# A change to a kernel

A Trainium2 kernel in Tile. Each change is traced through the code before it is run; then its result is given, and at the end why.

## The inputs

From the reference program:

~~~python
D_MODEL = 1024
BATCH = 1
SEQ = 1024
DEPTH = 1
CHUNK = 64
D_MIX = D_MODEL
D_A = D_MIX // 2
D_B = D_MIX - D_A
A_HEADS = 4
A_HEAD_DIM = D_A // A_HEADS
SGU_BLOCK = 128
B_HEADS = 4
B_V_DIM = D_B // B_HEADS
B_QK_DIM = B_V_DIM // 2
D_QK = B_HEADS * B_QK_DIM
QK_CONV = 4
D_FF = 2816
FFN_CONV = 3
LN_EPS = 1e-5
DEEPNORM_ALPHA = (2 * DEPTH) ** 0.25
DEEPNORM_BETA = (8 * DEPTH) ** -0.25
D_IN = 2 * D_A + 2 * D_QK + 2 * D_B + 2 * B_HEADS
SPLITS = [D_A, 2 * D_A, 2 * D_A + 2 * D_QK, 2 * D_A + 2 * D_QK + D_B,
          2 * D_A + 2 * D_QK + 2 * D_B, 2 * D_A + 2 * D_QK + 2 * D_B + B_HEADS]
kernel_name = 'hybrid_sgu_mlstm_deepnorm_encoder'
_first_inputs = setup_inputs
_narrow_inputs = setup_inputs
~~~

The reference program's inputs, by name, type and shape:

~~~text
x: float32 [1, 1024, 1024]
w_in: float32 [1, 1024, 2568]
b_igate: float32 [1, 4]
b_fgate: float32 [1, 4]
qk_conv_w: float32 [1, 4, 512]
qk_conv_b: float32 [1, 512]
sgu_w: float32 [1, 4, 128, 128]
sgu_b: float32 [1, 4, 128]
sgu_ln_g: float32 [1, 4, 128]
sgu_ln_b: float32 [1, 4, 128]
mh_norm_g: float32 [1, 4, 128]
w_out: float32 [1, 1024, 1024]
ln1_g: float32 [1, 1024]
ln1_b: float32 [1, 1024]
ffn_w_up: float32 [1, 1024, 5632]
ffn_conv_w: float32 [1, 3, 2816]
ffn_conv_b: float32 [1, 2816]
ffn_w_down: float32 [1, 2816, 1024]
ln2_g: float32 [1, 1024]
ln2_b: float32 [1, 1024]
~~~

## The kernel

This version passes the check below.

~~~python
from contextlib import ExitStack
import concourse.bass as bass
import concourse.tile as tile
from concourse import mybir
from concourse._compat import with_exitstack
from concourse.masks import make_identity
F32 = mybir.dt.float32
F32R = mybir.dt.float32r
AF = mybir.ActivationFunctionType
ALU = mybir.AluOpType
PSUM = bass.MemoryType.PSUM
DRAM = bass.MemoryType.DRAM
P = 128
D = 1024
T = 1024
NT = T // P
NK = D // P
NF = 22
H = 4
DK = 64
DV = 128
EPS = 1e-5
ALPHA = 2.0 ** 0.25
KSCALE = DK ** -0.5
NSW = 5
NWARM = 8
NRAW = 4
SLOT = 1040
@with_exitstack
def hybrid_encoder_layer(ctx, tc, xT, x, w_qk, w_vg, w_au, w_av, w_o, w_out, w_up, w_down,
                         b_i, b_f, qk_cw, qk_cb, sgu_wT, sgu_b, sgu_g, sgu_be, mh_g,
                         ln1_g, ln1_b, ln2_g, ln2_b, f_cw, f_cb, out):
    nc = tc.nc
    pool = ctx.enter_context(tc.tile_pool(name="static", bufs=1))
    tmp = ctx.enter_context(tc.tile_pool(name="tmp", bufs=2))
    psum = ctx.enter_context(tc.tile_pool(name="psum", bufs=4, space=PSUM))
    dpool = ctx.enter_context(tc.tile_pool(name="dram", bufs=1, space=DRAM))
    XH = [pool.tile([P, NK, 512], F32R, name=f"XH{i}") for i in range(2)]
    XL = [pool.tile([P, NK, 512], F32R, name=f"XL{i}") for i in range(2)]
    WH = [pool.tile([P, SLOT], F32R, name=f"WH{i}") for i in range(NSW)]
    WL = [pool.tile([P, SLOT], F32R, name=f"WL{i}") for i in range(NSW)]
    RAW = [pool.tile([P, SLOT // 2], F32, name=f"RAW{i}") for i in range(NRAW)]
    ACC = [pool.tile([P, 1032 if i < 4 else 1024], F32, name=f"ACC{i}") for i in range(8)]
    QK, E = ACC[0:4], ACC[4:6]
    mctx = ExitStack()
    mix = mctx.enter_context(tc.tile_pool(name="mix", bufs=1))
    S = [mix.tile([P, 1032 if 2 <= i < 6 else 1024], F32, name=f"S{i}") for i in range(12)]
    J = [mix.tile([P, 1024], F32R, name=f"J{i}") for i in range(2)]
    U, V, Y, M, C = ACC[6:8] + S[0:2], S[2:6], S[6:8], [S[8], E[0]], S[9:12]
    def mmps(name="mm"):
        return psum.tile([P, 512], F32, name="mm")
    def smps():
        return psum.tile([P, 512], F32, name="sm")
    def split_hi(hi, src):
        nc.scalar.copy(hi, src)
    def split_lo(lo, src, hi):
        nc.vector.tensor_tensor(lo, src, hi.bitcast(F32), op=ALU.subtract)
    chunks = []
    def add(ap, n):
        chunks.append((ap, n))
        return len(chunks) - 1
    c_qk = [add(w_qk[j], 1024) for j in range(4)]
    c_vg = [add(w_vg[j], 1040) for j in range(4)]
    c_au = [add(w_au[j], 1024) for j in range(4)]
    c_av = [add(w_av[j], 1024) for j in range(4)]
    c_oA = [add(w_out[k * P:(k + 1) * P, :], 1024) for k in range(4)]
    c_o = [add(w_o[j], 1024) for j in range(4)]
    c_oB = [add(w_out[k * P:(k + 1) * P, :], 1024) for k in range(4, 8)]
    groups = [[2 * g, 2 * g + 1] for g in range(9)] + [[18, 19, 20, 21]]
    events = []
    for f in range(NF):
        events.append(("up", f))
        for g in groups:
            if g[-1] + 1 == f or (f == NF - 1 and g[-1] == f):
                events.append(("down", g))
    c_up, c_dn = {}, {}
    for kind, v in events:
        if kind == "up":
            c_up[v] = (add(w_up[v, 0], 1024), add(w_up[v, 1], 1024))
        else:
            for f in v:
                c_dn[f] = add(w_down[f * P:(f + 1) * P, :], 1024)
    nraw = 0
    def load_part(n, lo, hi, first=False):
        nonlocal nraw
        raw = RAW[nraw % NRAW][:, 0:hi - lo]
        nraw += 1
        h, l = WH[n % NSW][:, lo:hi], WL[n % NSW][:, lo:hi]
        if first:
            load_x(0, 0, U)
            for a, b in ((0, P), (P, hi - lo)):
                nc.sync.dma_start(raw[:, a:b], chunks[n][0][:, lo + a:lo + b])
                split_hi(h[:, a:b], raw[:, a:b])
                split_lo(l[:, a:b], raw[:, a:b], h[:, a:b])
            return
        nc.sync.dma_start(raw, chunks[n][0][:, lo:hi])
        if n < 4:
            split_hi(h, raw)
            split_lo(l, raw, h)
            return
        with tc.high_priority():
            split_hi(h, raw)
            split_lo(l, raw, h)
    def load(n):
        if n < len(chunks):
            cols = chunks[n][1]
            load_part(n, 0, cols // 2)
            load_part(n, cols // 2, cols)
    def done(n):
        load(n + NSW)
    def wv(n, a):
        return (WH[n % NSW][:, 0:chunks[n][1]].rearrange("p (a b) -> p a b", a=a),
                WL[n % NSW][:, 0:chunks[n][1]].rearrange("p (a b) -> p a b", a=a))
    nc.vector.memset(ACC[5][:, 0:P], 0.0)
    warm = smps()
    for _ in range(NWARM):
        nc.tensor.matmul(warm[:, 0:P], ACC[5][:, 0:P], ACC[5][:, 0:P], start=True, stop=True)
    def load_x(k, hf, stage):
        raw = stage[k // 2][:, (k % 2) * 512:(k % 2) * 512 + 512]
        nc.sync.dma_start(raw, xT[k * P:(k + 1) * P, hf * 512:(hf + 1) * 512])
        if k == 0 and hf == 0:
            nc.vector.tensor_copy(XH[hf][:, k, :], raw)
        else:
            split_hi(XH[hf][:, k, :], raw)
        split_lo(XL[hf][:, k, :], raw, XH[hf][:, k, :])
    for k in range(NK):
        o = (k % 2) * 512
        load_part(c_qk[k // 2], o, o + 512, k == 0)
        if k > 0:
            load_x(k, 0, U)
    for k in range(NK):
        load_x(k, 1, V)
    for n in range(4, NSW):
        load(n)
    ident = pool.tile([P, P], F32, name="ident")
    make_identity(nc, ident)
    negh = pool.tile([P, H], F32, name="negh")
    nc.gpsimd.memset(negh, -0.5)
    qkcw = pool.tile([P, 16], F32, name="qkcw")
    nc.sync.dma_start(qkcw, qk_cw)
    qkcb = pool.tile([P, 4], F32, name="qkcb")
    nc.sync.dma_start(qkcb, qk_cb)
    gbias = pool.tile([P, 2, H], F32, name="gbias")
    nc.sync.dma_start(gbias[:, 0, :], b_i.partition_broadcast(P))
    nc.sync.dma_start(gbias[:, 1, :], b_f.partition_broadcast(P))
    mhg = pool.tile([P, 512], F32, name="mhg")
    nc.sync.dma_start(mhg, mh_g.partition_broadcast(P))
    swT = C[0][:, 0:512].rearrange("p (h i) -> p h i", h=H)
    nc.sync.dma_start(C[0][:, 0:512], sgu_wT)
    nc.gpsimd.memset(swT[64:128, :, 0:64], 0.0)
    sbb = C[0][:, 512:1024]
    nc.sync.dma_start(sbb, sgu_b.partition_broadcast(P))
    sg = C[1][:, 0:512]
    nc.sync.dma_start(sg, sgu_g.partition_broadcast(P))
    sbe = C[1][:, 512:1024]
    nc.sync.dma_start(sbe, sgu_be.partition_broadcast(P))
    pow_ins = []
    def rstd_of(var, n):
        ve = tmp.tile([P, n], F32, name=f"ve{n}")
        nc.vector.tensor_scalar(ve, var, EPS, None, op0=ALU.add)
        rs = tmp.tile([P, n], F32, name=f"rs{n}")
        pow_ins.append(nc.gpsimd.tensor_tensor(rs, ve, negh[:, 0:n], op=ALU.pow))
        return rs
    for f in range(4):
        nc.gpsimd.memset(QK[f][:, 0:3], 0.0)
    def mm3(ps, lh, ll, rh, rl, first, last):
        nc.tensor.matmul(ps, lh, rh, start=first, stop=False)
        nc.tensor.matmul(ps, lh, rl, start=False, stop=False)
        nc.tensor.matmul(ps, ll, rh, start=False, stop=last)
    ps4 = [mmps() for _ in range(4)]
    for k in range(NK):
        wh, wl = wv(c_qk[k // 2], 2)
        for f in range(4):
            fs = slice(f * P, (f + 1) * P)
            mm3(ps4[f], wh[:, k % 2, fs], wl[:, k % 2, fs], XH[0][:, k, :], XL[0][:, k, :], k == 0, k == NK - 1)
    for f in range(4):
        nc.scalar.copy(QK[f][:, 3:515], ps4[f])
    for f in range(4):
        fs = slice(f * P, (f + 1) * P)
        ps = mmps()
        for k in range(NK):
            wh, wl = wv(c_qk[k // 2], 2)
            mm3(ps, wh[:, k % 2, fs], wl[:, k % 2, fs], XH[1][:, k, :], XL[1][:, k, :], k == 0, k == NK - 1)
            if f == 3 and k % 2 == 1:
                done(c_qk[k // 2])
        nc.scalar.copy(QK[f][:, 515:1027], ps)
        ct = E[f % 2][:, 0:1024]
        nc.scalar.activation(ct, QK[f][:, 3:1027], AF.Identity, bias=qkcb[:, f:f + 1], scale=qkcw[:, f * 4 + 3:f * 4 + 4])
        for j in (2, 1, 0):
            nc.vector.scalar_tensor_tensor(ct, QK[f][:, j:j + 1024], qkcw[:, f * 4 + j:f * 4 + j + 1], ct,
                                           op0=ALU.mult, op1=ALU.add)
        nc.scalar.activation(QK[f][:, 0:1024], ct, AF.Silu)
    gates = pool.tile([P, 2, NT, H], F32, name="gates")
    vaug = [V[i][:, 0:1032].rearrange("p (c h d) -> p c h d", c=2, h=H) for i in range(4)]
    for i in range(4):
        nc.gpsimd.memset(vaug[i][:, :, :, DV:DV + 1], 1.0)
    def xs(t):
        ts_ = slice((t % 4) * P, (t % 4 + 1) * P)
        return XH[t // 4][:, :, ts_], XL[t // 4][:, :, ts_]
    def token_major(cset, t, width, ngrp, pss):
        xh, xl = xs(t)
        for k in range(NK):
            wh, wl = wv(cset[k // 2], 2)
            for lhs, rhs, i in ((xh, wh, 0), (xh, wl, 1), (xl, wh, 2)):
                for g in range(ngrp):
                    nc.tensor.matmul(pss[g][:, 0:width], lhs[:, k, :], rhs[:, k % 2, g * width:(g + 1) * width],
                                     start=(k == 0 and i == 0), stop=(k == NK - 1 and i == 2))
            if t == NT - 1 and k % 2 == 1:
                done(cset[k // 2])
    for t in range(NT):
        pss = [mmps(), mmps()]
        token_major(c_vg, t, 260, 2, pss)
        for g in range(2):
            nc.scalar.copy(vaug[t // 2][:, t % 2, 2 * g:2 * g + 2, 0:DV],
                           pss[g][:, 0:256].rearrange("p (h d) -> p h d", h=2))
            nc.vector.tensor_tensor(gates[:, g, t, :], pss[g][:, 256:260], gbias[:, g, :], op=ALU.add)
    R = NT * H
    g0 = E[0]
    def gt(i):
        return g0[0:R, i * P:(i + 1) * P]
    ge = pool.tile([R, 4], F32, name="ge")
    rows = pool.tile([P, 2 * R], F32, name="rows")
    mrow = pool.tile([P, R + H], F32, name="mrow")
    dec = pool.tile([P, R], F32, name="dec")
    decp = pool.tile([P, NT, 2], F32, name="decp")
    dg = pool.tile([R, 2, R], F32, name="dg")
    mcol = pool.tile([R, 2], F32, name="mcol")
    scr = dpool.tile([2, NT, H, P], F32, name="scr")
    ctok = pool.tile([P, 3, NT, H], F32, name="ctok")
    lf, zero, bb, uu, ml = gt(0), gt(1), gt(2), gt(4), gt(5)
    mm_, wi_, bm, kv = gt(0), gt(1), gt(3), gt(6)
    bend = bb[:, P - 1:P]
    wib = [C[2][:, 0:1024].rearrange("p (c f t) -> p c f t", c=4, f=2), E[1][:, 0:1024].rearrange("p (c f t) -> p c f t", c=4, f=2)]
    def gates_0():
        tp = smps()
        for g in range(2):
            nc.tensor.transpose(tp[0:R, g * P:(g + 1) * P], gates[:, g, :, :].rearrange("p c h -> p (c h)"), ident)
        zi, zf = tp[0:R, 0:P], tp[0:R, P:2 * P]
        az, ee, ww, ll, rw = gt(0), gt(1), gt(2), gt(3), gt(4)
        nc.scalar.activation(az, zf, AF.Abs)
        nc.scalar.activation(ee, az, AF.Exp, scale=-1.0)
        nc.vector.tensor_scalar(ww, ee, 1.0, None, op0=ALU.add)
        nc.scalar.activation(ll, ww, AF.Ln)
        nc.vector.reciprocal(rw, ww)
        nc.vector.scalar_tensor_tensor(ww, ww, 1.0, ee, op0=ALU.subtract, op1=ALU.subtract)
        nc.vector.tensor_tensor(ww, ww, rw, op=ALU.mult)
        nc.vector.tensor_tensor(ll, ll, ww, op=ALU.subtract)
        nc.vector.scalar_tensor_tensor(lf, zf, 0.0, ll, op0=ALU.min, op1=ALU.subtract)
        nc.vector.memset(zero, 0.0)
        nc.vector.tensor_tensor_scan(bb, lf, zero, 0.0, op0=ALU.add, op1=ALU.add)
        nc.vector.tensor_tensor(uu, zi, bb, op=ALU.subtract)
        nc.vector.tensor_tensor_scan(ml, uu, uu, -3.0e38, op0=ALU.max, op1=ALU.max)
        nc.vector.tensor_tensor(ge[:, 0:1], bend, ml[:, P - 1:P], op=ALU.add)
    def gates_1():
        hp = smps()
        nc.tensor.matmul(hp[:, 0:R], bend.broadcast_to([R, P]), ident[0:R, 0:R], start=True, stop=True)
        nc.tensor.matmul(hp[:, R:2 * R], ge[:, 0:1].broadcast_to([R, P]), ident[0:R, 0:R], start=True, stop=True)
        nc.vector.tensor_copy(rows, hp[:, 0:2 * R])
        nc.vector.memset(mrow[:, 0:H], 0.0)
        ar = rows[:, 0:R].rearrange("p (c h) -> p c h", h=H)
        gr = rows[:, R:2 * R].rearrange("p (c h) -> p c h", h=H)
        mo = mrow[:, H:H + R].rearrange("p (c h) -> p c h", h=H)
        for h in range(H):
            nc.vector.tensor_tensor_scan(mo[:, :, h], ar[:, :, h], gr[:, :, h], 0.0, op0=ALU.add, op1=ALU.max)
        nc.vector.tensor_tensor(dec, rows[:, 0:R], mrow[:, 0:R], op=ALU.add)
        nc.vector.tensor_tensor(dec, dec, mrow[:, H:H + R], op=ALU.subtract)
        nc.scalar.activation(dec, dec, AF.Exp)
        dec4 = dec.rearrange("p (c f q) -> p c f q", c=NT, q=2)
        for q in range(2):
            nc.vector.tensor_copy(decp[q * 64:(q + 1) * 64], dec4[q * 64:(q + 1) * 64, :, :, q])
        for i in range(2):
            nc.vector.tensor_tensor(dg[:, i, :], mrow[0:R, i * H:i * H + R], ident[0:R, 0:R], op=ALU.mult)
        nc.vector.tensor_reduce(mcol, dg, axis=mybir.AxisListType.X, op=ALU.add)
        nc.vector.tensor_scalar(mm_, ml, mcol[:, 0:1], None, op0=ALU.max)
        nc.sync.dma_start(scr[0].rearrange("c h t -> (c h) t"), mm_)
        nc.scalar.activation(wi_, mm_, AF.Exp, bias=mcol[:, 0:1], scale=-1.0)
        nc.sync.dma_start(scr[1].rearrange("c h t -> (c h) t"), wi_)
        nc.vector.tensor_tensor(bm, bb, mm_, op=ALU.add)
        nc.scalar.activation(bm, bm, AF.Exp, scale=-1.0)
        nc.vector.tensor_tensor(ge[:, 1:2], bend, mcol[:, 1:2], op=ALU.subtract)
        nc.scalar.activation(kv, uu, AF.Exp, bias=ge[:, 1:2])
    def gates_2():
        tp2 = smps()
        for i, s_ in enumerate((uu, bm, kv)):
            nc.tensor.transpose(tp2[:, i * R:(i + 1) * R], s_, ident[0:R, 0:R])
        nc.vector.tensor_copy(ctok.rearrange("p a c h -> p (a c h)"), tp2[:, 0:3 * R])
        for i in range(2):
            for q in range(2):
                for f in range(2):
                    nc.sync.dma_start(wib[i][q * 64:(q + 1) * 64, :, f, :], scr[1, 4 * i:4 * i + 4, 2 * f + q, :].partition_broadcast(64))
    Cst = None
    yv = [s_[:, 0:1024].rearrange("p (c h d) -> p c h d", c=2, h=H) for s_ in (Y[0], Y[1], V[0], V[1])]
    def load_m(p):
        mt = M[p % 2][:, 0:1024]
        nc.sync.dma_start(mt, scr[0, 2 * p:2 * p + 2].rearrange("c h t -> (c h t)").partition_broadcast(P))
        m3 = mt.rearrange("p (a t) -> p a t", t=P)
        nc.gpsimd.affine_select(out=m3, in_=m3, pattern=[[0, 2 * H], [1, P]], compare_op=ALU.is_ge, fill=1.0e30,
                                base=0, channel_multiplier=-1)
        for a in range(2 * H):
            nc.scalar.activation(m3[:, a, :], m3[:, a, :], AF.Exp, bias=ctok[:, 0, 2 * p + a // H, a % H:a % H + 1], scale=-1.0)
    stS, Cs = {}, {}
    def va_of(c):
        return vaug[c // 2][:, c % 2]
    def scores(c):
        cs = slice(c * P, (c + 1) * P)
        wt = M[(c // 2) % 2][:, 0:1024].rearrange("p (c f q t) -> p c f q t", c=2, f=2, q=2)[:, c % 2]
        st = []
        pss = [smps(), smps()]
        for f in range(2):
            for q in range(2):
                nc.tensor.matmul(pss[q][:, f * P:(f + 1) * P], QK[2 + f][q * 64:(q + 1) * 64, cs],
                                 QK[f][q * 64:(q + 1) * 64, cs], start=True, stop=True)
        for q in range(2):
            ps = pss[q]
            s_ = tmp.tile([P, 2, P], F32, name=f"st{q}")
            nc.vector.scalar_tensor_tensor(s_, ps[:, 0:256].rearrange("p (f t) -> p f t", f=2), KSCALE, wt[:, :, q, :],
                                           op0=ALU.mult, op1=ALU.mult)
            st.append(s_)
        kw = None
        if c < NT - 1:
            ps = smps()
            for f in range(2):
                nc.tensor.transpose(ps[:, f * P:(f + 1) * P], QK[2 + f][:, cs], ident)
            kw = tmp.tile([P, H, DK], F32, name="kw")
            nc.vector.scalar_tensor_tensor(kw, ps[:, 0:256].rearrange("p (h d) -> p h d", h=H), KSCALE,
                                           ctok[:, 2, c, :].unsqueeze(2).broadcast_to([P, H, DK]), op0=ALU.mult, op1=ALU.mult)
        qw = None
        if c > 0:
            qw = tmp.tile([P, 2, P], F32, name="qw")
            for f in range(2):
                nc.gpsimd.tensor_tensor(qw[:, f, :], QK[f][:, cs], wib[c // 4][:, c % 4, f, :], op=ALU.mult)
        if c % 2 == 1 and c // 2 + 2 < NT // 2:
            load_m(c // 2 + 2)
        stS[c] = (st, kw, qw)
    def outputs(c):
        st, kw, qw = stS.pop(c)
        va = va_of(c)
        if c < NT - 1:
            pu = smps()
            for f in range(2):
                for q in range(2):
                    nc.tensor.matmul(pu[q * 64:(q + 1) * 64, f * 129:(f + 1) * 129], kw[:, 2 * f + q, :], va[:, 2 * f + q, :],
                                     start=True, stop=True)
            Cn = Cs[c + 1] = tmp.tile([P, 2, DV + 1], F32, name="Cst")
            for f in range(2):
                if c == 0:
                    nc.vector.tensor_copy(Cn[:, f, :], pu[:, f * 129:(f + 1) * 129])
                else:
                    nc.vector.scalar_tensor_tensor(Cn[:, f, :], Cs[c][:, f, :], decp[:, c, f:f + 1], pu[:, f * 129:(f + 1) * 129],
                                                   op0=ALU.mult, op1=ALU.add)
        den = tmp.tile([P, 2, 2], F32, name="den")
        bst = tmp.tile([P, H, 6], F32, name="bst")
        mv = tmp.tile([P, H, 2], F32, name="mv")
        nums = [mmps(), mmps()]
        for f in range(2):
            fo = slice(f * 129, (f + 1) * 129)
            for q in range(2):
                nc.tensor.matmul(nums[q][:, fo], st[q][:, f, :], va[:, 2 * f + q, :], start=True, stop=(c == 0))
            if c > 0:
                for q in range(2):
                    nc.tensor.matmul(nums[q][:, fo], qw[q * 64:(q + 1) * 64, f, :], Cs[c][q * 64:(q + 1) * 64, f, :],
                                     start=False, stop=True)
        for q in range(2):
            pn = nums[q]
            n3 = pn[:, 0:258].rearrange("p (f d) -> p f d", f=2)
            nc.scalar.activation(den[:, :, q], n3[:, :, DV], AF.Abs)
            for f in range(2):
                nc.vector.bn_stats(bst[:, 2 * f + q, :], pn[:, f * 129:f * 129 + DV])
                nc.vector.bn_aggr(mv[:, 2 * f + q, :], bst[:, 2 * f + q, :])
        den4 = den.rearrange("p f q -> p (f q)")
        rr = tmp.tile([P, H], F32, name="rr")
        nc.vector.tensor_tensor(rr, den4, ctok[:, 1, c, :], op=ALU.max)
        nc.vector.reciprocal(rr, rr)
        ff = tmp.tile([P, H], F32, name="ff")
        nc.vector.tensor_tensor(ff, mv[:, :, 1], rr, op=ALU.mult)
        nc.vector.tensor_tensor(ff, ff, rr, op=ALU.mult)
        rs = rstd_of(ff, H)
        nc.vector.tensor_tensor(ff, rs, rr, op=ALU.mult)
        for h in range(H):
            f, q = h // 2, h % 2
            nc.vector.tensor_scalar(yv[c // 2][:, c % 2, h, :], nums[q][:, f * 129:f * 129 + DV], mv[:, h, 0:1], ff[:, h:h + 1],
                                    op0=ALU.subtract, op1=ALU.mult)
        yc = yv[c // 2][:, c % 2].rearrange("p h d -> p (h d)")
        nc.gpsimd.tensor_tensor(yc, yc, mhg, op=ALU.mult)
    unit = 0
    FIRST = 5
    def mlstm_step():
        nonlocal unit
        if unit == 0:
            gates_0()
        elif unit == 1:
            gates_1()
        elif unit == 2:
            gates_2()
            load_m(0)
            load_m(1)
        c = unit - FIRST
        if 0 <= c < NT:
            scores(c)
        if 1 <= c <= NT:
            outputs(c - 1)
        unit += 1
    uv = [s_[:, 0:1024].rearrange("p (c h i) -> p c h i", c=2, h=H) for s_ in U]
    for f in range(4):
        wh, wl = wv(c_au[f], NK)
        for hf in range(2):
            ps = mmps()
            for k in range(NK):
                mm3(ps, wh[:, k, :], wl[:, k, :], XH[hf][:, k, :], XL[hf][:, k, :], k == 0, k == NK - 1)
            for i in range(2):
                nc.scalar.activation(uv[2 * hf + i][:, :, f, :], ps[:, i * 256:(i + 1) * 256].rearrange("p (c t) -> p c t", c=2), AF.Gelu)
            mlstm_step()
        done(c_au[f])
    def gated(c):
        vg = vgs.pop(c)
        pg = smps()
        for h in range(H):
            nc.tensor.matmul(pg[:, h * P:(h + 1) * P], vg[:, h, :], swT[:, h, :], start=True, stop=True)
        sv = vg.rearrange("p h d -> p (h d)")
        nc.vector.tensor_tensor(sv, pg, sbb, op=ALU.add)
        uc = uv[c // 2][:, c % 2].rearrange("p h i -> p (h i)")
        nc.vector.tensor_tensor(uc, uc, sv, op=ALU.mult)
    vgs = {}
    for c in range(NT):
        ps = mmps()
        token_major(c_av, c, 512, 1, [ps])
        if c >= 2:
            gated(c - 2)
        mlstm_step()
        vg = vgs[c] = tmp.tile([P, H, P], F32, name="t2", bufs=3)
        nc.scalar.activation(vg.rearrange("p h d -> p (h d)"), ps, AF.Gelu)
        bst = tmp.tile([P, H, 6], F32, name="bst2")
        mv = tmp.tile([P, H, 2], F32, name="mv2")
        for h in range(H):
            nc.vector.bn_stats(bst[:, h, :], vg[:, h, :])
            nc.vector.bn_aggr(mv[:, h, :], bst[:, h, :])
        rs = rstd_of(mv[:, :, 1], H)
        for h in range(H):
            nc.vector.tensor_scalar(vg[:, h, :], vg[:, h, :], mv[:, h, 0:1], rs[:, h:h + 1], op0=ALU.subtract, op1=ALU.mult)
        vf = vg.rearrange("p h d -> p (h d)")
        nc.gpsimd.tensor_tensor(vf, vf, sg, op=ALU.mult)
        nc.gpsimd.tensor_tensor(vf, vf, sbe, op=ALU.add)
    acc = [a[:, 0:1024] for a in ACC]
    jit = 0
    def yj():
        nonlocal jit
        s_ = J[jit % 2]
        jit += 1
        return s_[:, 0:512], s_[:, 512:1024]
    def proj(cset, t, yh, yl, wcols):
        pss = [mmps(), mmps()]
        for k in range(4):
            n = cset[k]
            wh, wl = WH[n % NSW], WL[n % NSW]
            ks = slice(k * P, (k + 1) * P)
            for l_, r_, i in ((yh, wh, 0), (yh, wl, 1), (yl, wh, 2)):
                for g in range(2):
                    nc.tensor.matmul(pss[g], l_[:, ks], r_[:, g * 512:(g + 1) * 512], start=(k == 0 and i == 0),
                                     stop=(k == 3 and i == 2))
            if t == NT - 1:
                done(n)
        return pss
    def prepA(t):
        yh, yl = yj()
        src = uv[t // 2][:, t % 2].rearrange("p h i -> p (h i)")
        split_hi(yh, src)
        split_lo(yl, src, yh)
        return yh, yl
    ya = prepA(0)
    for t in range(NT):
        nc.sync.dma_start(acc[t], x[t * P:(t + 1) * P, :])
        pss = proj(c_oA, t, *ya, None)
        if t < 2:
            gated(NT - 2 + t)
        if t < NT - 1:
            ya = prepA(t + 1)
        for g in range(2):
            a = acc[t][:, g * 512:(g + 1) * 512]
            nc.vector.scalar_tensor_tensor(a, a, ALPHA, pss[g], op0=ALU.mult, op1=ALU.add)
    def prepB(t):
        yh, yl = yj()
        pt = smps()
        for h in range(H):
            nc.tensor.transpose(pt[:, h * P:(h + 1) * P], yv[t // 2][:, t % 2, h, :], ident)
        split_hi(yh, pt)
        split_lo(yl, pt, yh)
        return yh, yl
    for t in range(NT):
        ps = mmps()
        if t == NT - 1:
            yb = prepB(0)
        token_major(c_o, t, 512, 1, [ps])
        og = tmp.tile([P, 512], F32, name="t2", bufs=3)
        nc.scalar.activation(og, ps, AF.Sigmoid)
        yc = yv[t // 2][:, t % 2].rearrange("p h d -> p (h d)")
        nc.vector.tensor_tensor(yc, yc, og, op=ALU.mult)
    lng = [C[0][:, 0:1024], C[1][:, 0:1024]]
    nc.sync.dma_start(lng[0], ln1_g.partition_broadcast(P))
    nc.sync.dma_start(lng[1], ln1_b.partition_broadcast(P))
    def stats(a, pieces):
        bst = tmp.tile([P, len(pieces), 6], F32, name=f"lst{len(pieces)}")
        for i, (lo, hi) in enumerate(pieces):
            nc.vector.bn_stats(bst[:, i, :], a[:, lo:hi])
        return bst
    def moments(bst):
        mv = tmp.tile([P, 2], F32, name="lmv")
        nc.vector.bn_aggr(mv, bst.rearrange("p a b -> p (a b)"))
        return mv
    def ln_dve(a, lng, mv):
        nc.vector.scalar_tensor_tensor(a, a, mv[:, 0:1], lng[0], op0=ALU.subtract, op1=ALU.mult)
        rs = rstd_of(mv[:, 1:2], 1)
        nc.vector.scalar_tensor_tensor(a, a, rs, lng[1], op0=ALU.mult, op1=ALU.add)
    HALVES = ((0, 512), (512, 1024))
    def layer_norm(a, lng, mode):
        mv = moments(stats(a, HALVES))
        if mode == "dve":
            ln_dve(a, lng, mv)
            return
        rs = rstd_of(mv[:, 1:2], 1)
        if mode == "pool":
            nc.vector.tensor_scalar(a, a, mv[:, 0:1], rs, op0=ALU.subtract, op1=ALU.mult)
        else:
            nb = tmp.tile([P, 1], F32, name="lnb")
            nc.vector.tensor_scalar(nb, mv[:, 0:1], rs, -1.0, op0=ALU.mult, op1=ALU.mult)
            nc.scalar.activation(a, a, AF.Identity, bias=nb, scale=rs)
        if mode == "act":
            nc.vector.tensor_tensor(a, a, lng[0], op=ALU.mult)
        else:
            nc.gpsimd.tensor_tensor(a, a, lng[0], op=ALU.mult)
        if mode != "late":
            nc.gpsimd.tensor_tensor(a, a, lng[1], op=ALU.add)
    def x1T(t):
        xh, xl = xs(t)
        for g in range(2):
            pt = smps()
            for i in range(4):
                k = g * 4 + i
                nc.tensor.transpose(pt[:, i * P:(i + 1) * P], acc[t][:, k * P:(k + 1) * P], ident)
            p3 = pt.rearrange("p (i t) -> p i t", i=4)
            ksl = slice(g * 4, g * 4 + 4)
            split_hi(xh[:, ksl, :], p3)
            split_lo(xl[:, ksl, :], p3, xh[:, ksl, :])
    for t in range(NT):
        nb = prepB(t + 1) if t < NT - 1 else None
        pss = proj(c_oB, t, *yb, None)
        yb = nb
        for g in range(2):
            a = acc[t][:, g * 512:(g + 1) * 512]
            nc.vector.tensor_tensor(a, a, pss[g], op=ALU.add)
        layer_norm(acc[t], lng, "pool" if t < NT - 2 else "dve")
        if t >= 2:
            x1T(t - 2)
    mctx.close()
    ffn = ctx.enter_context(tc.tile_pool(name="ffn", bufs=1, reuse_waits="tile"))
    HT = [ffn.tile([P, 1024], F32R, name=f"HT{i}") for i in range(8)]
    GR = [ffn.tile([P, 1028], F32, name=f"GR{i}") for i in range(2)]
    lng = [ffn.tile([P, 1024], F32, name=f"LN{i}") for i in range(2)]
    fcw = ffn.tile([P, 3 * NF], F32, name="fcw")
    nc.sync.dma_start(fcw, f_cw)
    fcb = ffn.tile([P, NF], F32, name="fcb")
    nc.sync.dma_start(fcb, f_cb)
    nc.sync.dma_start(lng[0], ln2_g.partition_broadcast(P))
    nc.sync.dma_start(lng[1], ln2_b.partition_broadcast(P))
    for g in GR:
        nc.gpsimd.memset(g[:, 0:2], 0.0)
    def ht(f, hf):
        s_ = HT[(2 * f + hf) % 8]
        return s_[:, 0:512], s_[:, 512:1024]
    def up(f, halves=(0, 1), between=None):
        cg, cu = c_up[f]
        gr = GR[f % 2]
        for hf in halves:
            pss = []
            for n in (cg, cu):
                wh, wl = wv(n, NK)
                ps = mmps()
                for k in range(NK):
                    mm3(ps, wh[:, k, :], wl[:, k, :], XH[hf][:, k, :], XL[hf][:, k, :], k == 0, k == NK - 1)
                if hf == 1:
                    done(n)
                pss.append(ps)
                if between is not None and n == cg:
                    between()
            o = hf * 512
            nc.scalar.copy(gr[:, 2 + o:514 + o], pss[0])
            ct = tmp.tile([P, 512], F32, name="t2", bufs=3)
            nc.scalar.activation(ct, gr[:, 2 + o:514 + o], AF.Identity, bias=fcb[:, f:f + 1], scale=fcw[:, 3 * f + 2:3 * f + 3])
            for j in (1, 0):
                nc.vector.scalar_tensor_tensor(ct, gr[:, o + j:o + j + 512], fcw[:, 3 * f + j:3 * f + j + 1], ct,
                                               op0=ALU.mult, op1=ALU.add)
            nc.scalar.activation(ct, ct, AF.Gelu)
            hh, hl = ht(f, hf)
            nc.vector.tensor_tensor(ct, ct, pss[1], op=ALU.mult)
            split_hi(hh, ct)
            split_lo(hl, ct, hh)
    def final_tile(g, t):
        a = acc[t]
        ts_ = slice((t % 4) * P, (t % 4 + 1) * P)
        pieces = ((0, 512), (512, 768), (768, 1024))
        bst = tmp.tile([P, len(pieces), 6], F32, name="lst3")
        for i, (lo, hi) in enumerate(pieces):
            ps = smps()[:, 0:hi - lo]
            for f in g:
                n = c_dn[f]
                wh, wl = WH[n % NSW], WL[n % NSW]
                hh, hl = ht(f, t // 4)
                for l_, r_, j in ((hh, wh, 0), (hh, wl, 1), (hl, wh, 2)):
                    nc.tensor.matmul(ps, l_[:, ts_], r_[:, lo:hi], start=(f == g[0] and j == 0), stop=(f == g[-1] and j == 2))
            nc.vector.tensor_tensor(a[:, lo:hi], a[:, lo:hi], ps, op=ALU.add)
            nc.vector.bn_stats(bst[:, i, :], a[:, lo:hi])
        mv = moments(bst)
        rs = rstd_of(mv[:, 1:2], 1)
        p = acc[t - 1]
        late = nc.gpsimd.tensor_tensor(p, p, lng[1], op=ALU.add)
        tc.add_manual_dep(late.ins, pow_ins[-1].ins.name,
                          mybir.DependencyInfo(mybir.DependencyClass.NoSync, mybir.DependencyReason.DATA), reason="order on Pool")
        nc.sync.dma_start(out[(t - 1) * P:t * P, :], p)
        nc.vector.scalar_tensor_tensor(a, a, mv[:, 0:1], lng[0], op0=ALU.subtract, op1=ALU.mult)
        for lo, hi in ((0, 640), (640, 1024)):
            nc.vector.scalar_tensor_tensor(a[:, lo:hi], a[:, lo:hi], rs, lng[1][:, lo:hi], op0=ALU.mult, op1=ALU.add)
            nc.sync.dma_start(out[t * P:(t + 1) * P, lo:hi], a[:, lo:hi])
    def down(g):
        first, last = g[0] == 0, g[-1] == NF - 1
        for t in range(NT):
            if last and t == NT - 1:
                final_tile(g, t)
                continue
            pss = [smps(), smps()]
            for i, f in enumerate(g):
                n = c_dn[f]
                wh, wl = WH[n % NSW], WL[n % NSW]
                hh, hl = ht(f, t // 4)
                ts_ = slice((t % 4) * P, (t % 4 + 1) * P)
                for l_, r_, j in ((hh, wh, 0), (hh, wl, 1), (hl, wh, 2)):
                    for b in range(2):
                        nc.tensor.matmul(pss[b], l_[:, ts_], r_[:, b * 512:(b + 1) * 512], start=(i == 0 and j == 0),
                                         stop=(f == g[-1] and j == 2))
                if t == NT - 1:
                    done(n)
            for b in range(2):
                a = acc[t][:, b * 512:(b + 1) * 512]
                if first:
                    nc.vector.scalar_tensor_tensor(a, a, ALPHA, pss[b], op0=ALU.mult, op1=ALU.add)
                else:
                    nc.vector.tensor_tensor(a, a, pss[b], op=ALU.add)
            if last:
                layer_norm(acc[t], lng, "act" if t < NT - 2 else "late")
                if t < NT - 2:
                    nc.sync.dma_start(out[t * P:(t + 1) * P, :], acc[t])
    up(0, (0,), lambda: x1T(NT - 2))
    x1T(NT - 1)
    up(0, (1,))
    for kind, v in events[1:]:
        if kind == "up":
            up(v)
        else:
            down(v)
def kernel(**inputs):
    import numpy as np
    import concourse.bacc as bacc
    from concourse.bass_utils import run_bass_kernel_spmd
    c = np.ascontiguousarray
    x = c(inputs["x"][0])
    w_in = inputs["w_in"][0]
    w_k = w_in.reshape(NK, P, -1)
    def pairs(cols):
        w = w_k[:, :, cols]
        return c(w.reshape(4, 2, P, -1).transpose(0, 2, 1, 3).reshape(4, P, -1))
    vg_cols = np.concatenate([np.arange(1536, 1792), np.arange(2560, 2564), np.arange(1792, 2048), np.arange(2564, 2568)])
    arrays = {
        "xT": c(x.T),
        "x": x,
        "w_qk": pairs(slice(1024, 1536)),
        "w_vg": pairs(vg_cols),
        "w_au": c(w_k[:, :, 0:512].reshape(NK, P, 4, P).transpose(2, 1, 0, 3).reshape(4, P, NK * P)),
        "w_av": pairs(slice(512, 1024)),
        "w_o": pairs(slice(2048, 2560)),
        "w_out": c(inputs["w_out"][0]),
        "w_up": c(inputs["ffn_w_up"][0].reshape(NK, P, 2, NF, P).transpose(3, 2, 1, 0, 4).reshape(NF, 2, P, NK * P)),
        "w_down": c(inputs["ffn_w_down"][0]),
        "b_i": c(inputs["b_igate"][0]),
        "b_f": c(inputs["b_fgate"][0]),
        "qk_cw": c(inputs["qk_conv_w"][0].reshape(4, 4, P).transpose(2, 1, 0).reshape(P, 16)),
        "qk_cb": c(inputs["qk_conv_b"][0].reshape(4, P).T),
        "sgu_wT": c(inputs["sgu_w"][0].transpose(2, 0, 1).reshape(P, 512)),
        "sgu_b": c(inputs["sgu_b"][0].reshape(512)),
        "sgu_g": c(inputs["sgu_ln_g"][0].reshape(512)),
        "sgu_be": c(inputs["sgu_ln_b"][0].reshape(512)),
        "mh_g": c(inputs["mh_norm_g"][0].reshape(512)),
        "ln1_g": c(inputs["ln1_g"][0]),
        "ln1_b": c(inputs["ln1_b"][0]),
        "ln2_g": c(inputs["ln2_g"][0]),
        "ln2_b": c(inputs["ln2_b"][0]),
        "f_cw": c(inputs["ffn_conv_w"][0].reshape(3, NF, P).transpose(2, 1, 0).reshape(P, 3 * NF)),
        "f_cb": c(inputs["ffn_conv_b"][0].reshape(NF, P).T),
    }
    nc = bacc.Bacc("TRN2", target_bir_lowering=False, num_devices=1, dynamic_dma_scratch_size=1024)
    aps = {n: nc.dram_tensor(f"in_{n}_dram", a.shape, mybir.dt.from_np(a.dtype), kind="ExternalInput").ap()
           for n, a in arrays.items()}
    out = nc.dram_tensor("out_0_dram", (T, D), F32, kind="ExternalOutput").ap()
    with tile.TileContext(nc) as tc:
        hybrid_encoder_layer(tc, out=out, **aps)
    r = run_bass_kernel_spmd(nc, [{f"in_{n}_dram": a for n, a in arrays.items()}], core_ids=[0])
    return r.results[0]["out_0_dram"].reshape(1, T, D)
~~~

## The check

Each version is built for the chip and then run in the instruction-level simulator with its race detector on. The run must end, and the outputs must be finite and agree with the reference within bounds. A version can fail by a data race, a semaphore race, a deadlock, NaN or inf, wrong values, a read of memory that it has not written, or a refusal by the build. The simulator fills memory that was never written with NaN and refuses most reads of bytes that still belong to an earlier tile. Tile gives a tile its slot at its first write; tiles of one tag take their slots in the order in which the code first writes them, while other ready work may be reordered; a deadlock over slots is found when the kernel is built.

## Change 1, to the kernel above

~~~diff
--- before.py
+++ after.py
@@ -154,12 +154,11 @@
     nc.sync.dma_start(sg, sgu_g.partition_broadcast(P))
     sbe = C[1][:, 512:1024]
     nc.sync.dma_start(sbe, sgu_be.partition_broadcast(P))
-    pow_ins = []
     def rstd_of(var, n):
         ve = tmp.tile([P, n], F32, name=f"ve{n}")
         nc.vector.tensor_scalar(ve, var, EPS, None, op0=ALU.add)
         rs = tmp.tile([P, n], F32, name=f"rs{n}")
-        pow_ins.append(nc.gpsimd.tensor_tensor(rs, ve, negh[:, 0:n], op=ALU.pow))
+        nc.gpsimd.tensor_tensor(rs, ve, negh[:, 0:n], op=ALU.pow)
         return rs
     for f in range(4):
         nc.gpsimd.memset(QK[f][:, 0:3], 0.0)
@@ -395,10 +394,10 @@
             load_m(0)
             load_m(1)
         c = unit - FIRST
+        if 1 <= c <= NT:
+            outputs(c - 1)
         if 0 <= c < NT:
             scores(c)
-        if 1 <= c <= NT:
-            outputs(c - 1)
         unit += 1
     uv = [s_[:, 0:1024].rearrange("p (c h i) -> p c h i", c=2, h=H) for s_ in U]
     for f in range(4):
@@ -517,18 +516,9 @@
             ln_dve(a, lng, mv)
             return
         rs = rstd_of(mv[:, 1:2], 1)
-        if mode == "pool":
-            nc.vector.tensor_scalar(a, a, mv[:, 0:1], rs, op0=ALU.subtract, op1=ALU.mult)
-        else:
-            nb = tmp.tile([P, 1], F32, name="lnb")
-            nc.vector.tensor_scalar(nb, mv[:, 0:1], rs, -1.0, op0=ALU.mult, op1=ALU.mult)
-            nc.scalar.activation(a, a, AF.Identity, bias=nb, scale=rs)
-        if mode == "act":
-            nc.vector.tensor_tensor(a, a, lng[0], op=ALU.mult)
-        else:
-            nc.gpsimd.tensor_tensor(a, a, lng[0], op=ALU.mult)
-        if mode != "late":
-            nc.gpsimd.tensor_tensor(a, a, lng[1], op=ALU.add)
+        nc.vector.tensor_scalar(a, a, mv[:, 0:1], rs, op0=ALU.subtract, op1=ALU.mult)
+        nc.gpsimd.tensor_tensor(a, a, lng[0], op=ALU.mult)
+        nc.gpsimd.tensor_tensor(a, a, lng[1], op=ALU.add)
     def x1T(t):
         xh, xl = xs(t)
         for g in range(2):
@@ -593,68 +583,74 @@
             nc.vector.tensor_tensor(ct, ct, pss[1], op=ALU.mult)
             split_hi(hh, ct)
             split_lo(hl, ct, hh)
-    def final_tile(g, t):
+    def down_tile(g, t, pieces):
+        ts_ = slice((t % 4) * P, (t % 4 + 1) * P)
+        pss = [smps()[:, 0:hi - lo] for lo, hi in pieces]
+        for i, f in enumerate(g):
+            n = c_dn[f]
+            wh, wl = WH[n % NSW], WL[n % NSW]
+            hh, hl = ht(f, t // 4)
+            for l_, r_, j in ((hh, wh, 0), (hh, wl, 1), (hl, wh, 2)):
+                for ps, (lo, hi) in zip(pss, pieces):
+                    nc.tensor.matmul(ps, l_[:, ts_], r_[:, lo:hi], start=(i == 0 and j == 0),
+                                     stop=(f == g[-1] and j == 2))
+        return pss
+    def down(g):
+        for t in range(NT):
+            pss = down_tile(g, t, HALVES)
+            if t == NT - 1:
+                for f in g:
+                    done(c_dn[f])
+            for ps, (lo, hi) in zip(pss, HALVES):
+                a = acc[t][:, lo:hi]
+                if g[0] == 0:
+                    nc.vector.scalar_tensor_tensor(a, a, ALPHA, ps, op0=ALU.mult, op1=ALU.add)
+                else:
+                    nc.vector.tensor_tensor(a, a, ps, op=ALU.add)
+    def down_last(g):
+        def affine_g(t):
+            nc.vector.tensor_tensor(acc[t], acc[t], lng[0], op=ALU.mult)
+        def affine_b(t):
+            nc.gpsimd.tensor_tensor(acc[t], acc[t], lng[1], op=ALU.add)
+            nc.sync.dma_start(out[t * P:(t + 1) * P, :], acc[t])
+        for t in range(NT - 1):
+            a = acc[t]
+            pss = down_tile(g, t, HALVES)
+            for ps, (lo, hi) in zip(pss, HALVES):
+                nc.vector.tensor_tensor(a[:, lo:hi], a[:, lo:hi], ps, op=ALU.add)
+            mv = moments(stats(a, HALVES))
+            rs = rstd_of(mv[:, 1:2], 1)
+            if t > 0:
+                affine_g(t - 1)
+                affine_b(t - 1)
+            nb = tmp.tile([P, 1], F32, name="lnb")
+            nc.vector.tensor_scalar(nb, mv[:, 0:1], rs, -1.0, op0=ALU.mult, op1=ALU.mult)
+            nc.scalar.activation(a, a, AF.Identity, bias=nb, scale=rs)
+        t = NT - 1
         a = acc[t]
-        ts_ = slice((t % 4) * P, (t % 4 + 1) * P)
         pieces = ((0, 512), (512, 768), (768, 1024))
         bst = tmp.tile([P, len(pieces), 6], F32, name="lst3")
         for i, (lo, hi) in enumerate(pieces):
-            ps = smps()[:, 0:hi - lo]
-            for f in g:
-                n = c_dn[f]
-                wh, wl = WH[n % NSW], WL[n % NSW]
-                hh, hl = ht(f, t // 4)
-                for l_, r_, j in ((hh, wh, 0), (hh, wl, 1), (hl, wh, 2)):
-                    nc.tensor.matmul(ps, l_[:, ts_], r_[:, lo:hi], start=(f == g[0] and j == 0), stop=(f == g[-1] and j == 2))
+            ps, = down_tile(g, t, (pieces[i],))
+            if i == 2:
+                affine_g(t - 1)
             nc.vector.tensor_tensor(a[:, lo:hi], a[:, lo:hi], ps, op=ALU.add)
             nc.vector.bn_stats(bst[:, i, :], a[:, lo:hi])
         mv = moments(bst)
         rs = rstd_of(mv[:, 1:2], 1)
-        p = acc[t - 1]
-        late = nc.gpsimd.tensor_tensor(p, p, lng[1], op=ALU.add)
-        tc.add_manual_dep(late.ins, pow_ins[-1].ins.name,
-                          mybir.DependencyInfo(mybir.DependencyClass.NoSync, mybir.DependencyReason.DATA), reason="order on Pool")
-        nc.sync.dma_start(out[(t - 1) * P:t * P, :], p)
+        affine_b(t - 1)
         nc.vector.scalar_tensor_tensor(a, a, mv[:, 0:1], lng[0], op0=ALU.subtract, op1=ALU.mult)
         for lo, hi in ((0, 640), (640, 1024)):
             nc.vector.scalar_tensor_tensor(a[:, lo:hi], a[:, lo:hi], rs, lng[1][:, lo:hi], op0=ALU.mult, op1=ALU.add)
             nc.sync.dma_start(out[t * P:(t + 1) * P, lo:hi], a[:, lo:hi])
-    def down(g):
-        first, last = g[0] == 0, g[-1] == NF - 1
-        for t in range(NT):
-            if last and t == NT - 1:
-                final_tile(g, t)
-                continue
-            pss = [smps(), smps()]
-            for i, f in enumerate(g):
-                n = c_dn[f]
-                wh, wl = WH[n % NSW], WL[n % NSW]
-                hh, hl = ht(f, t // 4)
-                ts_ = slice((t % 4) * P, (t % 4 + 1) * P)
-                for l_, r_, j in ((hh, wh, 0), (hh, wl, 1), (hl, wh, 2)):
-                    for b in range(2):
-                        nc.tensor.matmul(pss[b], l_[:, ts_], r_[:, b * 512:(b + 1) * 512], start=(i == 0 and j == 0),
-                                         stop=(f == g[-1] and j == 2))
-                if t == NT - 1:
-                    done(n)
-            for b in range(2):
-                a = acc[t][:, b * 512:(b + 1) * 512]
-                if first:
-                    nc.vector.scalar_tensor_tensor(a, a, ALPHA, pss[b], op0=ALU.mult, op1=ALU.add)
-                else:
-                    nc.vector.tensor_tensor(a, a, pss[b], op=ALU.add)
-            if last:
-                layer_norm(acc[t], lng, "act" if t < NT - 2 else "late")
-                if t < NT - 2:
-                    nc.sync.dma_start(out[t * P:(t + 1) * P, :], acc[t])
-    up(0, (0,), lambda: x1T(NT - 2))
-    x1T(NT - 1)
-    up(0, (1,))
     for kind, v in events[1:]:
         if kind == "up":
             up(v)
+        elif v[-1] < NF - 1:
+            down(v)
         else:
-            down(v)
+            with tc.manual_schedule():
+                down_last(v)
 def kernel(**inputs):
     import numpy as np
     import concourse.bacc as bacc
~~~

### Trace

1. The hunks in order.
 - Hunk 1 drops the `pow_ins` list. The Pool `pow` in `rstd_of` stays, with tags `ve{n}` and `rs{n}`.
 - Hunk 2 swaps `outputs(c - 1)` and `scores(c)` inside `mlstm_step`. It touches tags `st0`, `st1`, `kw`, `qw`, `Cst` and `den`, and PSUM tags `sm` and `mm`.
 - Hunk 3 reduces `layer_norm` to its "dve" and "pool" paths.
 - Hunk 4 replaces `final_tile` and `down` with `down_tile`, `down` and `down_last`. It also deletes `up(0, (0,), lambda: x1T(NT - 2))`, `x1T(NT - 1)` and `up(0, (1,))`, and wraps the last group in `tc.manual_schedule()`.

2. Hunk 1: does a reader of `pow_ins` survive? Its only reader was the `add_manual_dep` call in `final_tile`, which is deleted as well. The `pow` still writes `rs` before `return rs`. No dangling name remains.

3. Hunk 2: does `outputs(c - 1)` find its data when it runs first?
 - At unit 5, c = 0: the outputs test fails and `scores(0)` stores `stS[0]`.
 - At unit 6, c = 1: `outputs(0)` pops `stS[0]` and writes `Cs[1]`; then `scores(1)` runs.
 - At unit 9, c = 4: `outputs(3)` reads `Cs[3]`, written by `outputs(2)` one unit earlier, and the `qw` of `scores(3)`.
 - At unit 13, c = 8: `outputs(7)` runs and no scores follow. Units 0 to 7 come from the U loop (4 x 2) and units 8 to 15 from the eight V trips, so unit 13 is reached.
 - `yv[2]` and `yv[3]` alias V[0] and V[1]. `outputs(4)` writes V[0], which held `vaug` for chunks 0 and 1, and those were last read by `outputs(1)`. At most one chunk's `st`, `kw` and `qw` is live when the next set is written, within the two slots. The swap closes.

4. Hunk 3: which modes are still passed? The remaining call is `layer_norm(acc[t], lng, "pool" if t < NT - 2 else "dve")`. For t = 0..5 it scales on VectorE, then multiplies and adds on Pool in SBUF. For t = 6 and 7 it returns after `ln_dve`. The "act" and "late" callers are gone, so this hunk closes.

5. Hunk 4, `down_tile`: are shapes and flags right? `HALVES` gives two [128, 512] fp32 outputs, one 2 KiB bank each. `start` is set at i = 0, j = 0 and `stop` at the last f with j = 2, once per separate tile. In `down_last` the pieces are 512, 256 and 256 columns, each with its own `smps()` tile. The four slots of tag `sm` suffice. `done(c_dn[f])` now follows all the matmuls of tile 7, in the same chunk order.

6. `down_last`: is each tile normalised and stored once?
 - t = 0 adds, takes moments and applies `Identity` with `nb` and `rs`.
 - t = 1 runs `affine_g(0)` and `affine_b(0)` and stores rows 0..127.
 - t = 6 stores tile 5. In the last part, i = 2 runs `affine_g(6)`, then `affine_b(6)` stores tile 6, and tile 7 goes out in two column ranges.
 All eight row blocks are covered. For tiles 0 to 6 the multiply by `lng[0]` is on VectorE and the add on Pool, both in SBUF. `tc.manual_schedule` is defined outside the printed lines, so nothing is concluded from it.

7. The deleted calls: does anything else run `up(0)`? The driver loop is still `for kind, v in events[1:]`. `events[0]` is `("up", 0)`, because the list is built from f = 0 and no group satisfies `g[-1] + 1 == 0`. The loop therefore begins at `("up", 1)`. No added line calls `up(0...)`. So `up` runs for f = 1..21 only.

8. Who writes HT[0] and HT[1] before their first read?
 - `ht(f, hf)` selects `HT[(2 * f + hf) % 8]`, and only `up` writes through it, by `split_hi(hh, ct)` and `split_lo(hl, ct, hh)`.
 - `up(1)` writes HT[2] and HT[3]; `up(2)` writes HT[4] and HT[5].
 - After f = 2 the event list places `("down", [0, 1])`, since `g[-1] + 1 == 2`.
 - `down([0, 1])`, t = 0, i = 0, f = 0 takes `ht(0, 0)`, which is HT[0], and issues a matmul with `l_[:, ts_]` = HT[0][:, 0:128] as stationary operand.
 - For t = 4 the same line reads HT[1].
 - The first writers of HT[0] and HT[1] are `up(4)`, which comes after `down([0, 1])` in the code.
 So these reads precede any write of the tiles. The `ffn` pool is opened after `mctx.close()`, so the bytes may be ones that the `mix` tiles used, or bytes never filled. Either way, nothing has written them under the name HT[0].

9. Is there a memset or DMA into HT that would save the read? The setup after `ffn` writes `fcw`, `fcb`, `lng[0]`, `lng[1]` and columns 0:2 of both GR tiles. HT gets nothing. The suspicion holds on every schedule, since the missing producer is absent from the program, not merely late.

10. What else went with the three lines?
 - `x1T(t - 2)` runs for t = 2..7, so tiles 0..5. `x1T(6)` and `x1T(7)` are gone. XH[1] and XL[1] columns 256:512 still hold the transposed input x, and `up(1)` with hf = 1 multiplies them as if they were the normalised activations. That is finite but wrong.
 - The chunk counts are 4 qk, 4 vg, 4 au, 4 av, 4 oA, 4 o and 4 oB, so `c_up[0]` is (28, 29), `c_up[1]` is (30, 31), `c_up[2]` is (32, 33), and `c_dn[0]`, `c_dn[1]` are 34 and 35.
 - `done(28)` and `done(29)` were the loads of chunks 33 and 34. Neither is issued now. `wv(33, NK)` in `up(2)` reads slot 3, which still holds chunk 28. Chunk 34 in slot 4 still holds chunk 29.
 These slots were written, so they alone would give wrong numbers.

11. Could the run stop earlier for another reason? The missing loads are simply not issued, so no instruction waits for them. GR[1] and GR[0] are written by `up(1)` and `up(2)` before their reads. No cycle over slots follows from the printed lines.

12. Weighing: the stale XH columns and stale weight slots feed finite wrong values from `up(1)` onward, but those would be seen only when outputs are compared. The read of HT[0] in `down([0, 1])` is certain on every schedule and is met before any output exists. Since HT[0] gets its slot only at a first write that comes later in the code, the builder might refuse such a read, but the printed lines do not show that. The forecast is a read of memory not written as this tile, with wrong values as the fallback.

Verdict before the run: it reads memory that it has not written, or goes out of bounds (chance of passing: 2 in 100).

### Result

The version read memory that it had not written, or went out of bounds.

~~~text
RuntimeError: Attempt to read data for sbuf tensor HT0_3254 (id: 234) accessed memory that's potentially conflicting with
  - S0_95 (line 47, id: 32)
~~~

## Why change 1 failed

Another version passed the same check. Against the failing version:

~~~diff
--- before.py
+++ after.py
@@ -643,6 +643,9 @@
         for lo, hi in ((0, 640), (640, 1024)):
             nc.vector.scalar_tensor_tensor(a[:, lo:hi], a[:, lo:hi], rs, lng[1][:, lo:hi], op0=ALU.mult, op1=ALU.add)
             nc.sync.dma_start(out[t * P:(t + 1) * P, lo:hi], a[:, lo:hi])
+    up(0, (0,), lambda: x1T(NT - 2))
+    x1T(NT - 1)
+    up(0, (1,))
     for kind, v in events[1:]:
         if kind == "up":
             up(v)
~~~

The change deleted the three calls before the driver loop: `up(0, (0,), lambda: x1T(NT - 2))`, `x1T(NT - 1)` and `up(0, (1,))`. The loop still runs over `events[1:]`, which skips `("up", 0)`, so the gated hidden block for f = 0 is never computed.

`ht(f, hf)` picks `HT[(2 * f + hf) % 8]`. `up(1)` fills HT[2] and HT[3], `up(2)` fills HT[4] and HT[5], and then `down([0, 1])` runs. Its f = 0 matmuls take `l_[:, ts_]` from HT[0], then from HT[1] for t >= 4. `up(4)`, the first writer of both, comes later in the code.

The `ffn` pool opens after `mctx.close()`, and the message shows that HT0's bytes conflict with S0, a tile of the closed `mix` pool. The reading instruction is not named; the f = 0 matmul of `down([0, 1])` at t = 0 is likely. The deciding rule, that the simulator refuses most reads of bytes still belonging to an earlier tile, comes from the check and shows in the message.

The restored `up(0, ...)` calls write HT[0] and HT[1] before that read, which is a cure. By the code a chip would be harmed too: it would multiply leftover bytes as activations (not run).

The trace in hindsight. Step 8 decided it, with step 7 showing that nothing else runs `up(0)` and step 9 that no memset or DMA fills HT.

The result settles two doubts: step 8's "ones that the `mix` tiles used, or bytes never filled" (S0's bytes), and step 12's possible refusal by the builder (the read itself was stopped).

Step 10's second faults recount correctly: columns 256:512 of XH[1] and XL[1] are stale, and chunks 33 and 34 are never loaded into slots 3 and 4. The passing version has neither, since the restored lines call `x1T(6)`, `x1T(7)`, `done(28)` and `done(29)`. Step 6 left `tc.manual_schedule` open as unprinted; the passing version keeps it.

To carry over. When an edit rewrites the code around a driver loop that starts at `events[1:]`, check that the skipped first event is still issued elsewhere. For each tile that the first consumer reads, find the call that writes it earlier, and list the loads and transposes that went with a deleted call.
